# A change to a kernel

A Trainium2 kernel in raw Bass. Each change is traced through the code before it is run; then its result is given, and at the end why.

## The inputs

From the reference program:

~~~python
D_MODEL = 1024
BATCH = 1
SEQ = 1024
DEPTH = 2
CHUNK = 64
N_A_LAYERS = DEPTH // 2
N_B_LAYERS = DEPTH - N_A_LAYERS
GMLP_BLOCK = 128
GMLP_FFN = 4 * D_MODEL
GMLP_HALF = GMLP_FFN // 2
GMLP_GROUPS = 8
GMLP_GROUP_DIM = GMLP_HALF // GMLP_GROUPS
HEAD_DIM = 64
N_Q_HEADS = D_MODEL // HEAD_DIM
N_KV_HEADS = max(N_Q_HEADS // 8, 1)
Q_PER_KV = N_Q_HEADS // N_KV_HEADS
WINDOW = 128
WINDOW_CHUNKS = WINDOW // CHUNK
ROPE_THETA = 10000.0
D_FF = -(-8 * D_MODEL // (3 * 256)) * 256
EPS = 1e-6
MASK_VALUE = -1e30
kernel_name = "yoco_gmlp_swa_sink_hybrid"
_drawn_inputs = setup_inputs
def setup_inputs(seed: int = 0) -> dict:
    key = jax.random.key(seed)
    ks = jax.random.split(key, 24)
    f32 = jnp.float32
    nrm = lambda k, shape, sc: jax.random.normal(k, shape, f32) * sc
    gain = lambda k, shape: 1.0 + 0.02 * jax.random.normal(k, shape, f32)
    return {
        "x": jax.random.normal(ks[0], (BATCH, SEQ, D_MODEL), f32),
        "norm_mix_pre": gain(ks[1], (DEPTH, D_MODEL)),
        "norm_mix_post": gain(ks[2], (DEPTH, D_MODEL)),
        "norm_ffn_pre": gain(ks[3], (DEPTH, D_MODEL)),
        "norm_ffn_post": gain(ks[4], (DEPTH, D_MODEL)),
        "a_w_in": nrm(ks[5], (N_A_LAYERS, D_MODEL, GMLP_FFN), D_MODEL ** -0.5),
        "a_b_in": nrm(ks[6], (N_A_LAYERS, GMLP_FFN), 0.02),
        "a_ln_g": gain(ks[7], (N_A_LAYERS, GMLP_HALF)),
        "a_ln_b": nrm(ks[8], (N_A_LAYERS, GMLP_HALF), 0.02),
        "a_w_s": nrm(ks[9], (N_A_LAYERS, GMLP_GROUPS, GMLP_BLOCK, GMLP_BLOCK), GMLP_BLOCK ** -0.5),
        "a_b_s": gain(ks[10], (N_A_LAYERS, GMLP_GROUPS, GMLP_BLOCK)),
        "a_w_out": nrm(ks[11], (N_A_LAYERS, GMLP_HALF, D_MODEL), GMLP_HALF ** -0.5),
        "kv_norm": gain(ks[12], (D_MODEL,)),
        "w_kv": nrm(ks[13], (D_MODEL, 2 * N_KV_HEADS * HEAD_DIM), D_MODEL ** -0.5),
        "b_w_q": nrm(ks[14], (N_B_LAYERS, D_MODEL, N_Q_HEADS * HEAD_DIM), D_MODEL ** -0.5),
        "b_sinks": nrm(ks[15], (N_B_LAYERS, N_Q_HEADS), 1.0),
        "b_w_o": nrm(ks[16], (N_B_LAYERS, N_Q_HEADS * HEAD_DIM, D_MODEL), (N_Q_HEADS * HEAD_DIM) ** -0.5),
        "f_w_gate_up": nrm(ks[17], (DEPTH, D_MODEL, 2 * D_FF), D_MODEL ** -0.5),
        "f_w_down": nrm(ks[18], (DEPTH, D_FF, D_MODEL), D_FF ** -0.5),
    }
def setup_inputs(seed=0):
    import zlib
    import numpy as np
    out = dict(_drawn_inputs(seed))
    spreads = {}
    factors = {'norm_ffn_post': 3.617,
     'a_ln_g': 13.704,
     'a_ln_b': 13.962,
     'a_b_s': 12.205,
     'kv_norm': 18.281,
     'b_sinks': 64.0}
    for name, (base, spread) in spreads.items():
        noise = np.random.default_rng([zlib.crc32(name.encode()), seed]).standard_normal(out[name].shape)
        drawn = base * np.exp(spread * noise) if base else spread * noise
        out[name] = __import__('jax').numpy.asarray(drawn.astype(out[name].dtype))
    for name, factor in factors.items():
        out[name] = (out[name] * factor).astype(out[name].dtype)
    return out
~~~

## The kernel

This version passes the check below. Parts that the changes do not touch are left out, as marked.

~~~python
import numpy as np
import concourse.bass as bass
from concourse import mybir
from concourse.alu_op_type import AluOpType as ALU
F32 = mybir.dt.float32
F32R = mybir.dt.float32r
ACT = mybir.ActivationFunctionType
AX_X = mybir.AxisListType.X
ds = bass.ds
P = 128
D = 1024
S = 1024
KT = D // P
TT = S // P
HALF = 512
GMLP_FFN = 4 * D
GMLP_HALF = GMLP_FFN // 2
GROUPS = 8
PAIR = 2 * P
assert GMLP_HALF // GROUPS == PAIR
D_FF = -(-8 * D // (3 * 256)) * 256
HEAD = 64
CHUNK = 64
NCHUNK = S // CHUNK
SCALE = 1.0 / float(np.sqrt(HEAD))
EPS = 1e-6
GMLP_CHUNKS = GMLP_HALF // PAIR
FFN_CHUNKS = D_FF // PAIR
V_TILES = GMLP_HALF // P
Q_PAIRS = D // PAIR
G, U, W2 = 0, 1, 2
# ... lines 32 to 40 left out
DOWN_FFN0 = 2 * GMLP_CHUNKS
DOWN_O = DOWN_FFN0 + 2 * FFN_CHUNKS
DOWN_FFN1 = DOWN_O + 2 * Q_PAIRS
DOWN_END = DOWN_FFN1 + 2 * FFN_CHUNKS
# ... lines 45 to 51 stand in the diff
USE_FFN1 = (USE_O[0], USE_O[1] + Q_PAIRS // 2, USE_O[2] + Q_PAIRS // 2)
PROJ_V = 0
PROJ_KV = PROJ_V + 2 * V_TILES
PROJ_Q = PROJ_KV + 4
PROJ_END = PROJ_Q + 2 * (D // P)
TR_COLS = 1
TR_NORM = lambda n: TR_COLS + 2 * TT * n + (2 if n else 0)
TR_WS = TR_COLS + 2 * TT
O_ORDER = ((0, 0), (0, 1), (1, 0), (1, 1), (2, 0), (3, 0), (2, 1), (3, 1))
NKV = 2
NPAIR = 4
def wait_apart(eng, sem, value):
    eng.wait_ge(sem, value)
    eng.nop(nofuse=True)
def build_trunk(nc, x, norm_mix_pre, norm_mix_post, norm_ffn_pre, norm_ffn_post, a_w_in, a_b_in, a_ln_g,
                a_ln_b, a_w_s, a_b_s, a_w_out, kv_norm, w_kv, b_w_q, b_sinks, b_w_o, f_w_gate_up,
                f_w_down, rope_cos, rope_sin, out):
    KB = 1024
    place = {"at": -(-nc.sbuf_base // 64) * 64}
    def sb(name, shape, dtype=F32, at=None):
        size = int(np.prod(shape[1:])) * 4
        if at is None:
            at = place["at"]
            place["at"] = -(-(at + size) // 64) * 64
        t = nc.alloc_sbuf_tensor_at(name, list(shape), dtype, offset=at)
        return t
    here = lambda: place["at"]
    acc = sb("acc", [P, TT, D])
    XH = sb("XH", [P, KT, S], F32R)
# ... lines 81 to 86 stand in the diff
    raw = [sb(f"raw{s}", [P, 8 * PAIR]) for s in range(3)]
    at_hid = here()
    hidH = sb("hidH", [P, 2, HALF], F32R)
# ... lines 90 to 106 stand in the diff
    sink = sb("sink", [P, NKV, NPAIR])
    vmean = sb("vmean", [P, TT, 2])
# ... lines 109 to 114 left out
    neg_sink = sb("neg_sink", [P, NKV, NPAIR])
    a_neg = sb("a_neg", [P, NKV, NPAIR])
    a_off = sb("a_off", [P, NKV, NPAIR])
    a_snk = sb("a_snk", [P, NKV, NPAIR])
# ... lines 119 to 136 stand in the diff
    x_in = x.rearrange("a (m p) d -> (a m) p d", p=P)
    out_t = out.rearrange("a (m p) d -> (a m) p d", p=P)
# ... lines 139 to 141 left out
    sem = nc.alloc_semaphore
    loaded = [sem(f"loaded{s}") for s in range(3)]
    normed_v = sem("normed_v")
    w_ready = [sem(f"w_ready{s}") for s in range(3)]
    pool_step = sem("pool_step")
    proj_full = sem("proj_full")
    act_full = sem("act_full")
    act_ready = sem("act_ready")
    mul_full = sem("mul_full")
# ... lines 151 to 153 left out
    down_full = sem("down_full")
    down_added = sem("down_added")
    acc_zero = sem("acc_zero")
    tr_full = sem("tr_full")
    tr_hi = sem("tr_hi")
    tr_free = sem("tr_free")
# ... lines 160 to 173 left out
    ws_masked = sem("ws_masked")
    sink_loaded = sem("sink_loaded")
# ... lines 176 to 185 stand in the diff
    v_parked = sem("v_parked")
    v_stat = sem("v_stat")
    v_root = sem("v_root")
    ln_step = sem("ln_step")
    bias_done = sem("bias_done")
# ... lines 191 to 204 stand in the diff
    def f(ap):
        return ap.bitcast(F32)
    def in_tile(t, b):
        v = t[:, :].rearrange("p (k f) -> p k f", k=KT)
        return lambda k: v[:, k, b * P:(b + 1) * P]
    with nc.Block() as block:
        @block.sync
        def _(sp):
            def load_in(s, use, src, first=False):
                if not first:
                    sp.wait_ge(w_ready[s], use)
                sp.dma_start(raw[s][:, :].rearrange("p (k f) -> p k f", k=KT),
                             src.rearrange("(k p) f -> p k f", p=P)).then_inc(loaded[s], 16)
# ... lines 218 to 227 left out
            def norm_tile(n, m, par, more):
                if n:
                    sp.wait_ge(h_new, TT * (n - 1) + m + 1)
                    sp.dma_start(h_to[n][ds(m, 1)].rearrange("a p d -> (a p) d"), hout[:, par, :]).then_inc(h_stored[par], 16)
                else:
                    sp.wait_ge(rt_ready, m + 1)
                if more:
                    sp.dma_start(hin[:, par, :], h_from[n][ds(m + 2, 1)].rearrange("a p d -> (a p) d")).then_inc(h_loaded[par], 16)
            def norm(n, between=lambda: None):
# ... lines 237 to 242 left out
                for m in (TT - 2, TT - 1):
                    norm_tile(n, m, m % 2, False)
            def ffn(layer):
                use = (USE_FFN0, USE_FFN1)[layer]
                gu, down = f_w_gate_up[layer], f_w_down[layer]
                def chunk(c):
                    load_in(G, use[G] + c, gu[:, ds(c * PAIR, PAIR)])
                    load_in(U, use[U] + c, gu[:, ds(c * PAIR + D_FF, PAIR)])
                    load_down(use[W2] + c, down[ds(c * PAIR, PAIR), :])
                return chunk
            rows = sg[:, 0, 0:P]
            srcs = [norm_mix_pre[0], norm_mix_pre[1], norm_ffn_pre[0], norm_ffn_pre[1], kv_norm, a_b_in[0]]
            at = 0
            for src in srcs:
                r = src.rearrange("(k p) -> k p", p=P)
                sp.dma_start(rows[at:at + r.shape[0], :], r).then_inc(consts, 16)
# ... lines 259 to 286 left out
            def load_v(g):
                sp.dma_start(raw[U][:, :], v_dram[ds(g, 1)].rearrange("a p n -> (a p) n")).then_inc(loaded[U], 16)
                for e, src in enumerate((a_ln_g, a_ln_b)):
                    sp.dma_start(lngb[:, e, :], src[0:1, ds(g * PAIR, PAIR)].to_broadcast([P, PAIR])).then_inc(loaded[U], 16)
            sp.wait_ge(v_parked, 16 * GMLP_CHUNKS)
# ... lines 292 to 298 stand in the diff
            chunk(0)
            sp.wait_ge(prod_ready, 2 * 2 * GMLP_CHUNKS)
            norm_loads(1)
            norm(1)
            with sp.Fori(1, FFN_CHUNKS) as c:
                chunk(c)
            def load_q(s, use, j):
                sp.wait_ge(w_ready[s], use)
                for b in range(2):
                    for g in range(NKV):
                        dst = raw[s][:, :].rearrange("p (k b g f) -> p k b g f", k=KT, b=2, g=NKV)[:, :, b, g, :]
                        at = (g * 8 + j * 2 + b) * HEAD
                        src = b_w_q[0][:, at:at + HEAD].rearrange("(k p) f -> p k f", p=P)
# ... lines 312 to 325 left out
            def load_o(j):
                s = (W2, U)[j % 2]
                if j:
                    sp.wait_ge(w_ready[s], USE_O[s] + j // 2)
                else:
                    sp.wait_ge(q_done, 2 + 2 * (D // P))
                for g in range(NKV):
                    dst = raw[s][g * HEAD:(g + 1) * HEAD, :].rearrange("p (t n) -> p t n", t=2)
                    lo = g * 512 + j * 2 * HEAD
                    src = b_w_o[0][lo:lo + 2 * HEAD, :].rearrange("(t p) n -> p t n", p=HEAD)
# ... lines 336 to 346 stand in the diff
                chunk(c)
            for par in range(2):
                sp.wait_ge(h_stored[par], 16 * (TT // 2) * 3)
            norm_loads(4)
            norm(4)
            for par in range(2):
                sp.wait_ge(h_stored[par], 16 * (TT // 2) * 4)
        @block.gpsimd
        def _(pool):
            total = {"gain": 0, "split": 0}
            def body(i, rounds, uses):
                gains, done = KT * sum(u[3] is not None for u in uses), 0
                for n, (s, use, data, gain, free) in enumerate(uses):
                    pool.wait_ge(*data)
                    if gain is not None:
                        pool.nop(nofuse=True)
                        for k in range(KT):
                            r = raw[s][:, k * PAIR:(k + 1) * PAIR]
                            nc.gpsimd.tensor_scalar(r, r, cols[:, gain + k:gain + k + 1], 0.0, ALU.mult, ALU.add).then_inc(gain_step, 1)
                        done += KT
                        pool.wait_ge(gain_step, i * gains + (total["gain"] + done))
                    if free is not None:
                        pool.wait_ge(*free)
                    pool.nop(nofuse=True)
                    nc.gpsimd.tensor_scalar(WH[s][:, :], raw[s][:, :], 1.0, 0.0, ALU.mult, ALU.add).then_inc(split_step, 1)
                    pool.wait_ge(split_step, i * len(uses) + (total["split"] + n + 1))
                    nc.gpsimd.tensor_tensor(WL[s][:, :], raw[s][:, :], f(WH[s][:, :]), ALU.subtract).then_inc(w_ready[s], 1)
                total["gain"] += gains * rounds
                total["split"] += len(uses) * rounds
# ... lines 376 to 379 left out
            def zero_acc(n):
                for m in range(TT):
                    pool.wait_ge(tr_full, TR_NORM(n) + 2 * m + 2)
                    nc.gpsimd.memset(acc[:, m, :], 0.0).then_inc(acc_zero, 1)
            pool.wait_ge(tr_free, 1)
# ... lines 385 to 387 left out
            with pool.Fori(0, V_TILES // 4 - 1) as i:
                body(i, V_TILES // 4 - 1, [(s, i + 1, (loaded[s], i * 16 + 32), gm, (proj_full, i * 8 + v))
# ... lines 390 to 400 stand in the diff
            loads_q = (loads_kv[0] + 1, loads_kv[1], loads_kv[2])
            loads_o = (loads_q[0] + 2 * Q_PAIRS, loads_q[1] + 2 * Q_PAIRS, loads_q[2])
            loads_ffn1 = (loads_o[0], loads_o[1] + Q_PAIRS, loads_o[2] + Q_PAIRS)
            def ffn(layer, n, before):
                use, loads = ((USE_FFN0, loads_ffn0), (USE_FFN1, loads_ffn1))[layer]
# ... lines 406 to 416 left out
            body(0, 1, [(G, USE_KV[G], (loaded[G], 16 * (loads_kv[G] + 1)), GAIN_KV, (act_full, end_ffn0))])
            for j in range(Q_PAIRS):
                s = (U, G)[j % 2]
# ... lines 420 to 463 stand in the diff
        def _(pe):
            def pair3(dst, wh, wl, xh, xl, first, last):
                nc.tensor.matmul(dst, wh, xh, start=first, stop=False)
                nc.tensor.matmul(dst, wh, xl, start=False, stop=False)
                return nc.tensor.matmul(dst, wl, xh, start=False, stop=last)
            def project(dst, s, tile, b, half):
                wh, wl = tile(WH[s], b), tile(WL[s], b)
                for k in range(KT):
                    t = slice(half * HALF, (half + 1) * HALF)
                    mm = pair3(dst, wh(k), wl(k), XH[:, k, t], XL[:, k, t], k == 0, k == KT - 1)
                return mm
            def down(n, half_of_x=None, x_pair=None, s=W2, between=lambda: None):
                for m in range(4):
                    for o in range(2):
# ... lines 478 to 480 left out
                        dst = bank[4 + q % 2][:, :]
                        for t in range(2):
                            if x_pair is None:
                                lh, ll = hidH[:, t, m * P:(m + 1) * P], hidL[:, t, m * P:(m + 1) * P]
                            else:
                                tok = slice(half_of_x * HALF + m * P, half_of_x * HALF + (m + 1) * P)
# ... lines 487 to 494 left out
            def transposes(src, dst):
                for q in range(4):
                    mm = nc.tensor.transpose(dst[:, q * P:(q + 1) * P], src[:, q * P:(q + 1) * P], ident[:, :])
                return mm
            def norm_tile(n, m):
                pe.wait_ge(rt_ready, m + (TT * n + 1))
                for q in range(2):
                    before = m * 2 + TR_NORM(n) + q - 1
                    pe.wait_ge(tr_free, max(before, TR_COLS))
                    transposes(acc[:, m, q * HALF:(q + 1) * HALF], bank[6 + q]).then_inc(tr_full, 1)
            def x_ready(n, half):
                pe.wait_ge(tr_free, TR_NORM(n) + TT * (half + 1))
            def stage_ins(stage, half, s, full, first_bank, after=lambda b: None):
                free = act_ready if first_bank == 0 else prod_ready
                for b in range(2):
                    if not (isinstance(stage, int) and stage == 0):
                        pe.wait_ge(free, stage * 2 + (b - 1))
                    project(bank[first_bank + b][:, :], s, in_tile, b, half).then_inc(full, 1)
                    after(b)
            def hidden_ready(stage):
# ... lines 515 to 531 stand in the diff
                base, dbase = STAGE_FFN[layer], (DOWN_FFN0, DOWN_FFN1)[layer]
                n = 2 * layer + 1
                for h in range(2):
                    st = c * 2 + (base + h)
                    with_norm = first and h == 0
                    if h == 0:
                        pe.wait_ge(w_ready[G], c + (use[G] + 1))
# ... lines 539 to 546 left out
            def down_step(stage, n, use, c, h):
                hidden_ready(stage)
                if h == 1:
                    pe.wait_ge(w_ready[W2], c + (use[W2] + 1))
                down(n)
            def gmlp_chunk(g, first):
                for h in range(2):
                    st = g * 2 + h
                    if h == 0:
                        pe.wait_ge(w_ready[G], g + (USE_GMLP[G] + 1))
                    stage_ins(st, h, G, act_full, 0)
# ... lines 558 to 564 stand in the diff
            nc.tensor.transpose(bank[6][:, 0:NCOLS], sg[0:NCOLS, 0, 0:P], ident[0:NCOLS, 0:NCOLS]).then_inc(tr_full, 1)
            for m in range(TT // 2):
                norm_tile(0, m)
# ... lines 568 to 613 left out
            def last_down(stage, n, norm):
# ... lines 615 to 618 left out
                if norm < 4:
                    for m in range(2 if norm == 2 else 0, TT // 2):
                        norm_tile(norm, m)
                    x_ready(norm, 0)
            last_down(STAGE_FFN[0] - 1, DOWN_FFN0 - 1, 1)
# ... lines 624 to 697 stand in the diff
                attend(m * 2 + 1, 1)
            attend(NCHUNK, 0)
            attend(NCHUNK + 1, 1)
            pe.wait_ge(o_lo, NKV * NCHUNK)
# ... lines 702 to 715 left out
        def _(act):
# ... lines 717 to 751 left out
            def last_steps(n):
                if n:
                    act.wait_ge(down_added, DOWN_BANKS * DOWN_BEFORE_NORM[n])
# ... lines 755 to 757 left out
                if n < 4:
                    norm_step(n, TT, 0, False, True, True)
# ... lines 760 to 769 stand in the diff
                if not (first and q < 2):
                    act.wait_ge(vtr_full, idx - 1)
                act.nop(nofuse=True)
                nc.scalar.activation(sg[:, q % 2, :], bank[q % 4][:, :], ACT.Gelu_apprx_tanh,
                                     bias=cols[:, ds(i * 4 + (BIAS_IN + V_TILES + 2 * (q // 4) + q % 2), 1)]).then_inc(v_act, 1)
# ... lines 775 to 795 left out
            def gmlp(g, first):
                for h in range(2):
                    stage(g * 2 + h, ACT.Gelu_apprx_tanh, lambda b: cols[:, ds(g * 2 + (BIAS_IN + b), 1)], first and h == 0)
# ... lines 799 to 816 left out
            def plain_and_rotated(r, full, src):
                e = r % 2
                act.wait_ge(proj_full, full)
                if r >= 2:
                    act.wait_ge(q_done, r - 1)
                nc.scalar.activation(qplain[e], src[:, :], ACT.Copy)
                for q in range(4):
                    a, b = q * 32, (q ^ 1) * 32
                    op = nc.scalar.activation(qrot[e][a:a + 32, :], src[b:b + 32, :], ACT.Copy)
# ... lines 826 to 839 stand in the diff
                first = isinstance(n, int) and n == 0
                act.wait_ge(s_max, u * 3 + 3)
                if not first:
                    act.wait_ge(p_full, u - 1)
                lo = CHUNK if first else 0
                nc.scalar.activation(a_snk[:, kv, :], a_off[:, kv, :], ACT.Exp)
                for j in range(NPAIR):
# ... lines 847 to 858 stand in the diff
                r = slice(kv * HEAD, (kv + 1) * HEAD)
                nc.scalar.activation(XH[r, :, ds(n * CHUNK, CHUNK)],
                                     bank[2 + kv][r, :].rearrange("p (t c) -> p t c", t=KT), ACT.Copy).then_inc(o_hi, 1)
            def attend(n):
# ... lines 863 to 875 stand in the diff
                attend(n)
            attend(NCHUNK)
            attend(NCHUNK + 1)
            act.wait_ge(down_added, DOWN_BANKS * (DOWN_BEFORE_NORM[3] - 2))
# ... lines 880 to 883 left out
        def _(dve):
# ... lines 885 to 895 left out
            def norm_step(n, k, par, has1, has2, has3, down=None):
# ... lines 897 to 910 left out
                if two:
                    src = (hout if post else hin)[:, 1 - par, :]
# ... lines 913 to 915 left out
                if one:
# ... lines 917 to 922 left out
                    dve.wait_ge(h_loaded[par], H_LOADS[n] + (k - par) * 8 + 16)
                    if n > 1 or not isinstance(k, int) or k > 1:
                        dve.wait_ge(h_stored[par], (k - par) * 8 + 16 * (TT // 2) * (n - 1))
                    dve.wait_ge(scaled, k + (TT * (n - 1) + 1))
                    nc.vector.tensor_tensor(hout[:, par, :], hin[:, par, :], a, ALU.add).then_inc(h_new, 1)
                    piece(3)
# ... lines 929 to 935 stand in the diff
            def first_step(n, k, down=None):
                norm_step(n, k, k % 2, True, k > 0, k > 1, down)
# ... lines 938 to 944 left out
            dve.wait_ge(tr_full, 1)
            nc.vector.tensor_copy(cols[:, :], bank[6][:, 0:NCOLS]).then_inc(tr_free, 1)
            for k in range(4):
                first_step(0, k)
            last_steps(0)
# ... lines 950 to 958 stand in the diff
                dve.wait_ge(vtr_full, idx + 1)
                h, b = (q // 2) % 2, q % 2
                if q % 4 == 0 and not (first and q == 0):
                    dve.wait_ge(v_parked, i * 32 + 4 * q)
                src = bank[6 + q % 2][:, :].rearrange("p (m d) -> p m d", m=4)
# ... lines 964 to 980 left out
            def layer_norm(g):
                dve.wait_ge(loaded[U], g * 48 + 48)
                for m in range(TT):
                    op = nc.vector.tensor_scalar(vg[:, m, :], vg[:, m, :], vmean[:, m, 0:1], vrstd[:, m:m + 1],
                                                 ALU.subtract, ALU.mult)
                op.then_inc(ln_step, 1)
                dve.wait_ge(ln_step, g * 2 + 1)
# ... lines 988 to 994 stand in the diff
            def gmlp(g, first):
                for h in range(2):
                    st = g * 2 + h
                    if not (first and h == 0):
                        add_down(g * 2 + (h - 1), half=1 - h)
                    for b in range(2):
                        dve.wait_ge(mul_full, st * 2 + (b + 1))
                        mixed = bank[2 + b][:, :].rearrange("p (m i) -> p m i", m=4)
                        nc.vector.tensor_tensor(mixed, mixed, bs[:, ds(g, 1), :].to_broadcast([P, 4, P]), ALU.add).then_inc(bias_done, 1)
                        dve.wait_ge(bias_done, st * 2 + (b + 1))
                        dve.wait_ge(act_ready, st * 2 + (b + 1))
                        nc.vector.tensor_tensor(sg[:, b, :], bank[2 + b][:, :], sg[:, b, :], ALU.mult).then_inc(prod_ready, 1)
                    for b in range(2):
                        hidden_lo(st, b)
# ... lines 1009 to 1018 left out
            def ffn(layer, zeroed):
# ... lines 1020 to 1039 left out
                chunk(FFN_CHUNKS - 1, False, last=True)
                for k in (2, 3):
# ... lines 1042 to 1060 stand in the diff
                dve.wait_ge(s_full, u + 1)
                sc = bank[kv][:, :].rearrange("p (j m) -> p j m", j=NPAIR)[:, :, lo:P]
                nc.vector.reduce_max(a_max[:, kv, :], sc, AX_X).then_inc(s_max, 1)
                dve.wait_ge(s_max, u * 3 + 1)
                nc.vector.scalar_tensor_tensor(out=a_neg[:, kv, :], in0=a_max[:, kv, :], scalar=-SCALE, in1=neg_sink[:, kv, :],
                                               op0=ALU.mult, op1=ALU.min).then_inc(s_max, 1)
                dve.wait_ge(s_max, u * 3 + 2)
                nc.vector.tensor_tensor(a_off[:, kv, :], sink[:, kv, :], a_neg[:, kv, :], ALU.add).then_inc(s_max, 1)
            def normalise(n, kv):
                u = n * NKV + kv
                dve.wait_ge(s_exp, u + 1)
                nc.vector.tensor_tensor(a_den[:, kv, :], a_sum[:, kv, :], a_snk[:, kv, :], ALU.add).then_inc(s_norm, 1)
                dve.wait_ge(s_norm, u * 3 + 1)
# ... lines 1074 to 1083 stand in the diff
                nc.vector.tensor_tensor(XL[r, :, ds(n * CHUNK, CHUNK)], bank[2 + kv][r, :].rearrange("p (t c) -> p t c", t=KT),
                                        f(XH[r, :, ds(n * CHUNK, CHUNK)]), ALU.subtract).then_inc(o_lo, 1)
            def attend(n):
                known = isinstance(n, int)
                for kv in range(NKV):
                    if not known or n < NCHUNK:
                        maxima(n, kv)
# ... lines 1091 to 1098 stand in the diff
            nc.vector.tensor_scalar(neg_sink[:, :, :], sink[:, :, :], -1.0, None, ALU.mult)
            for kv in range(NKV):
                nc.vector.memset(prob[kv][:, :, 0:CHUNK], 0.0)
# ... lines 1102 to 1118 left out
def rope_tables():
    pos = np.arange(S, dtype=np.float32)
    inv = (np.float32(1.0) / (np.float32(10000.0) ** (np.arange(0, HEAD, 2, dtype=np.float32) / np.float32(HEAD)))).astype(np.float32)
# ... lines 1122 to 1140 left out
~~~

## The check

Each version is built for the chip and then run in the instruction-level simulator with its race detector on. The run must end, and the outputs must be finite and agree with the reference within bounds. A version can fail by a data race, a semaphore race, a deadlock, NaN or inf, wrong values, a read of memory that it has not written, or a refusal by the build. The simulator fills memory that was never written with NaN and refuses most reads of bytes that still belong to an earlier tile. The race detector takes semaphore waits and drains, with what follows from them, as order. Queue order serves between TensorE's matmuls and transposes, except in the row-tile case below; on another engine it does not order a compute instruction's write after an earlier compute instruction's read, whatever the distance. It also counts as data races, when nothing orders them, two engines on one PSUM bank and 32-partition quadrant, reads included; two matmuls from different row tiles of one tiling mode into one bank and quadrant; and two Pool instructions in which different Q7 cores both read or both write the same 16 partitions, the cores being counted from each operand's start partition. A wait on an engine's compute instruction covers its earlier compute instructions. Most reads of SBUF or PSUM bytes last written under another tensor's name are refused, padding included.

## Change 1, to the kernel above

~~~diff
--- before.py
+++ after.py
@@ -45,7 +45,7 @@
 DOWN_BANKS = 8
 USE_V = (0, None, 0)
 USE_GMLP = (V_TILES // 4, 0, V_TILES // 4)
-USE_FFN0 = (USE_GMLP[0] + GMLP_CHUNKS, GMLP_CHUNKS, USE_GMLP[2] + GMLP_CHUNKS)
+USE_FFN0 = (USE_GMLP[0] + GMLP_CHUNKS, 0, USE_GMLP[2] + GMLP_CHUNKS)
 USE_KV = tuple(u + FFN_CHUNKS for u in USE_FFN0)
 USE_Q = (USE_KV[0] + 1, USE_KV[1], USE_KV[2])
 USE_O = (USE_Q[0] + Q_PAIRS // 2, USE_Q[1] + Q_PAIRS // 2, USE_Q[2])
@@ -81,6 +81,9 @@
     XL = sb("XL", [P, KT, S], F32R)
     at_w = here()
     WH = [sb(f"WH{s}", [P, 8 * PAIR], F32R) for s in range(3)]
+    prob = [sb(f"prob{k}", [P, NPAIR, P], at=at_w + 2 * KB * k) for k in range(NKV)]
+    pT = [sb(f"pT{k}", [P, HALF], at=at_w + 4 * KB + 2 * KB * k) for k in range(NKV)]
+    vn = sb("vn", [P, TT, PAIR], at=at_w + 8 * KB)
     cosT = sb("cosT", [P, S], at=at_w + 16 * KB)
     sinT = sb("sinT", [P, S], at=at_w + 20 * KB)
     WL = [sb(f"WL{s}", [P, 8 * PAIR], F32R) for s in range(3)]
@@ -90,17 +93,17 @@
     hidL = sb("hidL", [P, 2, HALF], F32R)
     stats = sb("stats", [P, TT, V_TILES, 6], at=at_hid)
     vshift = sb("vshift", [P, TT, P], at=at_hid)
+    kz1 = sb("kz1", [P, S], at=at_hid + 4 * KB)
     sg = sb("sg", [P, 2, HALF])
     junk = sb("junk", [P, D])
     gpost = sb("gpost", [P, D])
     at_e = here()
     hin = sb("hin", [P, 2, D])
     hout = sb("hout", [P, 2, D])
-    wsH = sb("wsH", [P, GROUPS, P], F32R, at=at_e)
-    wsL = sb("wsL", [P, GROUPS, P], F32R, at=at_e + 4 * KB)
+    wsT = sb("wsT", [P, GROUPS, P], at=at_e)
     bs = sb("bs", [P, GROUPS, P], at=at_e + 8 * KB)
     lngb = sb("lngb", [P, 2, PAIR], at=at_e + 12 * KB)
-    kT = sb("kT", [P, S], at=at_e)
+    kz = [sb("kz0", [P, S], at=at_e), kz1]
     vt = sb("vt", [P, TT, P], at=at_e + 4 * KB)
     ident = sb("ident", [P, P])
     cols = sb("cols", [P, NCOLS])
@@ -119,18 +122,9 @@
     a_sum = sb("a_sum", [P, NKV, NPAIR])
     a_den = sb("a_den", [P, NKV, NPAIR])
     a_inv = sb("a_inv", [P, NKV, NPAIR])
-    qcH = [WH[1][:, e * 1024:e * 1024 + 512].rearrange("p (t c) -> p t c", t=KT) for e in range(2)]
-    qcL = [WL[1][:, e * 1024:e * 1024 + 512].rearrange("p (t c) -> p t c", t=KT) for e in range(2)]
-    kcH = [WH[1][:, e * 1024 + 512:e * 1024 + 640] for e in range(2)]
-    kcL = [WL[1][:, e * 1024 + 512:e * 1024 + 640] for e in range(2)]
-    vcH = [WH[1][:, e * 1024 + 640:e * 1024 + 768] for e in range(2)]
-    vcL = [WL[1][:, e * 1024 + 640:e * 1024 + 768] for e in range(2)]
-    pTH = [WH[0][:, k * HALF:(k + 1) * HALF] for k in range(NKV)]
-    pTL = [WL[0][:, k * HALF:(k + 1) * HALF] for k in range(NKV)]
-    prob = [raw[0][:, k * HALF:(k + 1) * HALF].rearrange("p (j m) -> p j m", j=NPAIR) for k in range(NKV)]
     qplain = [raw[2][:, e * 1024:e * 1024 + 512] for e in range(2)]
     qrot = [raw[2][:, e * 1024 + 512:(e + 1) * 1024] for e in range(2)]
-    qT = acc
+    qT = acc[:, :, :].rearrange("p m n -> p (m n)")
     bank = [nc.alloc_psum_tensor(f"bank{b}", [P, HALF], F32) for b in range(8)]
     h_dram = [nc.dram_tensor(f"h{n}", [TT, P, D], F32, kind="Internal").ap() for n in range(1, 4)]
     v_dram = nc.dram_tensor("v_park", [GMLP_CHUNKS, P, TT * PAIR], F32, kind="Internal").ap()
@@ -176,10 +170,6 @@
     bs_loaded = sem("bs_loaded")
     gain_step = sem("gain_step")
     split_step = sem("split_step")
-    q_prep_hi = sem("q_prep_hi")
-    q_prep = sem("q_prep")
-    v_prep_hi = sem("v_prep_hi")
-    v_prep = sem("v_prep")
     v_act = sem("v_act")
     vtr_full = sem("vtr_full")
     vtr_free = sem("vtr_free")
@@ -191,14 +181,14 @@
     q_copied = sem("q_copied")
     rope_step = sem("rope_step")
     q_done = sem("q_done")
+    vT_copied = sem("vT_copied")
     v_copied = sem("v_copied")
     s_full = sem("s_full")
     s_max = sem("s_max")
     s_exp = sem("s_exp")
     s_norm = sem("s_norm")
     p_full = sem("p_full")
-    p_hi = sem("p_hi")
-    p_lo = sem("p_lo")
+    p_copied = sem("p_copied")
     o_full = sem("o_full")
     o_hi = sem("o_hi")
     o_lo = sem("o_lo")
@@ -292,7 +282,7 @@
             load_v(0)
             with sp.Fori(1, GMLP_CHUNKS) as g:
                 load_in(G, g + USE_GMLP[G], w_in[:, ds(g * PAIR, PAIR)])
-                sp.wait_ge(w_ready[U], g)
+                sp.wait_ge(normed_v, g)
                 load_v(g)
                 load_down(g + USE_GMLP[W2], a_w_out[0, ds(g * PAIR, PAIR), :])
             chunk = ffn(0)
@@ -336,11 +326,9 @@
                     sp.dma_start(dst, src).then_inc(loaded[s], 16)
             for j in range(Q_PAIRS):
                 load_o(j)
-            sp.wait_ge(v_prep, NCHUNK)
+            sp.wait_ge(o_full, NKV * NCHUNK)
             norm_loads(3)
             chunk = ffn(1)
-            sp.wait_ge(s_norm, 3 * NKV * NCHUNK)
-            sp.wait_ge(p_full, NKV * NCHUNK)
             chunk(0)
             norm(3)
             with sp.Fori(1, FFN_CHUNKS) as c:
@@ -390,11 +378,10 @@
                                            for s, v in ((G, 4), (W2, 8))])
             def gmlp(g, frees):
                 return [(G, g + USE_GMLP[G], (loaded[G], (g + USE_GMLP[G]) * 16 + 16), gm, frees[0]),
-                        (U, g, (normed_v, g + 1), None, frees[1]),
-                        (W2, g + USE_GMLP[W2], (loaded[W2], (g + USE_GMLP[W2]) * 16 + 16), None, frees[2])]
-            body(0, 1, gmlp(0, ((proj_full, 2 * V_TILES - 4), None, (proj_full, 2 * V_TILES))))
+                        (W2, g + USE_GMLP[W2], (loaded[W2], (g + USE_GMLP[W2]) * 16 + 16), None, frees[1])]
+            body(0, 1, gmlp(0, ((proj_full, 2 * V_TILES - 4), (proj_full, 2 * V_TILES))))
             with pool.Fori(0, GMLP_CHUNKS - 1) as i:
-                body(i, GMLP_CHUNKS - 1, gmlp(i + 1, ((act_full, i * 4 + 4), (mul_full, i * 4 + 4),
+                body(i, GMLP_CHUNKS - 1, gmlp(i + 1, ((act_full, i * 4 + 4),
                                                       (down_full, i * 2 * DOWN_BANKS + 2 * DOWN_BANKS))))
             loads_ffn0 = (USE_FFN0[G], 3 * GMLP_CHUNKS, USE_FFN0[W2])
             loads_kv = tuple(n + FFN_CHUNKS for n in loads_ffn0)
@@ -420,44 +407,9 @@
                 free = (mul_full, end_ffn0) if j == 0 else (proj_full, PROJ_Q + 4 * (j - 1))
                 body(0, 1, [(s, USE_Q[s] + j // 2, (loaded[s], 16 * (loads_q[s] + 4 * (j // 2 + 1))), GAIN_MIX[1], free)])
             pool.wait_ge(q_done, 2 + 2 * (D // P))
-            pool.wait_ge(v_copied, 2)
-            def prepare_q(n, par):
-                if not isinstance(n, int) or n > 1:
-                    wait_apart(pool, s_full, n * NKV - NKV)
-                first = isinstance(n, int) and n == 0
-                keys = slice(CHUNK if first else 0, P)
-                parts = [(kcH[par][:, keys], kcL[par][:, keys], kT[:, 0:CHUNK] if first else kT[:, ds(n * CHUNK - CHUNK, P)]),
-                         (qcH[par], qcL[par], qT[:, :, ds(n * CHUNK, CHUNK)])]
-                for hi, lo, src in parts:
-                    op = nc.gpsimd.tensor_copy(hi, src)
-                op.then_inc(q_prep_hi, 1)
-                wait_apart(pool, q_prep_hi, n + 1)
-                for hi, lo, src in parts:
-                    op = nc.gpsimd.tensor_tensor(lo, src, f(hi), ALU.subtract)
-                op.then_inc(q_prep, 1)
-            def prepare_v(n, par, m):
-                if not isinstance(n, int) or n > 1:
-                    wait_apart(pool, o_full, n * NKV - NKV)
-                src = (vshift, vt)[par][:, ds(m, 1), :].rearrange("p a n -> p (a n)")
-                nc.gpsimd.tensor_copy(vcH[par], src).then_inc(v_prep_hi, 1)
-                wait_apart(pool, v_prep_hi, n + 1)
-                nc.gpsimd.tensor_tensor(vcL[par], src, f(vcH[par]), ALU.subtract).then_inc(v_prep, 1)
-            prepare_q(0, 0)
-            prepare_q(1, 1)
-            prepare_v(0, 0, 0)
-            prepare_q(2, 0)
-            prepare_v(1, 1, 0)
-            with pool.Fori(1, NCHUNK // 2 - 1) as m:
-                prepare_q(m * 2 + 1, 1)
-                prepare_v(m * 2, 0, m)
-                prepare_q(m * 2 + 2, 0)
-                prepare_v(m * 2 + 1, 1, m)
-            prepare_q(NCHUNK - 1, 1)
-            for n in (NCHUNK - 2, NCHUNK - 1):
-                prepare_v(n, n % 2, n // 2)
             for j in range(Q_PAIRS):
                 s = (W2, U)[j % 2]
-                free = (o_full, NKV * NCHUNK) if j == 1 else (down_full, DOWN_BANKS * (DOWN_O + 2 * max(j - 1, 0)))
+                free = (proj_full, PROJ_Q + 12) if j == 1 else (down_full, DOWN_BANKS * (DOWN_O + 2 * max(j - 1, 0)))
                 body(0, 1, [(s, USE_O[s] + j // 2, (loaded[s], 16 * (loads_o[s] + 2 * (j // 2 + 1))), None, free)])
             ffn(1, 3, ((o_full, NKV * NCHUNK), (down_full, DOWN_BANKS * DOWN_FFN1), (down_full, DOWN_BANKS * (DOWN_FFN1 - 1))))
         @block.tensor
@@ -515,17 +467,14 @@
                 pe.wait_ge(hid_hi, stage * 2 + 2)
                 pe.wait_ge(hid_lo, stage * 2 + 2)
             def mix(stage, group, half):
-                v = lambda t: t[:, :].rearrange("p (m d) -> p m d", m=TT)
-                vh, vl = v(WH[U]), v(WL[U])
-                wg = lambda t: t[:, ds(group, 1), :].rearrange("p a i -> p (a i)")
+                wg = wsT[:, ds(group, 1), :].rearrange("p a i -> p (a i)")
                 for b in range(2):
                     if not (isinstance(stage, int) and stage == 0):
                         pe.wait_ge(prod_ready, stage * 2 + (b - 1))
                     for q in range(4):
                         m = half * 4 + q
                         dst = bank[2 + b][:, q * P:(q + 1) * P]
-                        d = slice(b * P, (b + 1) * P)
-                        mm = pair3(dst, vh[:, m, d], vl[:, m, d], wg(wsH), wg(wsL), True, True)
+                        mm = nc.tensor.matmul(dst, vn[:, m, b * P:(b + 1) * P], wg, start=True, stop=True)
                     mm.then_inc(mul_full, 1)
             def ffn_chunk(layer, c, first):
                 use = (USE_FFN0, USE_FFN1)[layer]
@@ -558,7 +507,7 @@
                     if not (first and h == 0):
                         down_step(g * 2 + (h - 1), g * 2 + (h - 1), USE_GMLP, g, h)
                     if h == 0:
-                        pe.wait_ge(w_ready[U], g + 1)
+                        pe.wait_ge(normed_v, g + 1)
                     mix(st, g, h)
             pe.wait_ge(consts, 16 * 6)
             pe.wait_ge(ident_done, 1)
@@ -624,74 +573,72 @@
             ffn(0, 1)
             last_down(STAGE_FFN[1] - 1, DOWN_O - 1, 2)
             pe.wait_ge(w_ready[G], USE_KV[G] + 1)
-            wv = [t[:, :].rearrange("p (k f) -> p k f", k=KT) for t in (WH[G], WL[G])]
             for h in range(2):
                 if h:
                     x_ready(2, 1)
-                project(bank[h][:, :], G, in_tile, 0, h).then_inc(proj_full, 1)
-                if h == 0:
-                    norm_tile(2, 4)
-                for q in range(4):
-                    tok = slice((h * 4 + q) * P, (h * 4 + q + 1) * P)
-                    dst = bank[2 + h][:, q * P:(q + 1) * P]
-                    for k in range(KT):
-                        nc.tensor.matmul(dst, XH[:, k, tok], wv[0][:, k, P:PAIR], start=(k == 0), stop=False)
-                        nc.tensor.matmul(dst, XH[:, k, tok], wv[1][:, k, P:PAIR], start=False, stop=False)
-                        mm = nc.tensor.matmul(dst, XL[:, k, tok], wv[0][:, k, P:PAIR], start=False, stop=(k == KT - 1))
-                mm.then_inc(proj_full, 1)
-                if h == 0:
-                    for m in range(5, TT):
-                        norm_tile(2, m)
+                for b in range(2):
+                    project(bank[2 * b + h][:, :], G, in_tile, b, h).then_inc(proj_full, 1)
+                    if h == 0:
+                        for m in (4 + 2 * b, 5 + 2 * b):
+                            norm_tile(2, m)
             for j in range(Q_PAIRS):
                 s = (U, G)[j % 2]
                 pe.wait_ge(w_ready[s], USE_Q[s] + j // 2 + 1)
-                for b in range(2):
-                    for h in range(2):
-                        q = 4 * j + 2 * b + h
+                for h in range(2):
+                    for b in range(2):
+                        q = 4 * j + 2 * h + b
                         if q in (2, 3):
-                            pe.wait_ge(v_copied, q - 1)
+                            pe.wait_ge(vT_copied, q - 1)
                         else:
                             pe.wait_ge(q_copied, q + 1 if q < 2 else q - 1)
-                        project(bank[2 * b + h][:, :], s, in_tile, b, h).then_inc(proj_full, 1)
-            def scores(n, par, kv):
+                        project(bank[2 * h + b][:, :], s, in_tile, b, h).then_inc(proj_full, 1)
+                        if q == 1:
+                            for half in range(2):
+                                pe.wait_ge(vT_copied, half + 1)
+                                transposes(sg[:, half, :], bank[6 + half]).then_inc(vtr_full, 1)
+            def scores(n, kv):
                 u = n * NKV + kv
-                if kv == 0:
-                    pe.wait_ge(q_prep, n + 1)
                 first = isinstance(n, int) and n == 0
                 if not first:
                     pe.wait_ge(s_exp, u - 1)
-                rows = slice(kv * HEAD, (kv + 1) * HEAD)
-                keys = slice(CHUNK if first else 0, P)
+                lo = CHUNK if first else 0
+                keys = slice(0, CHUNK) if first else ds(n * CHUNK - CHUNK, P)
                 for j in range(NPAIR):
-                    q = slice(2 * j, 2 * j + 2)
-                    dst = bank[kv][:, j * P + keys.start:(j + 1) * P]
-                    mm = pair3(dst, qcH[par][rows, q, :], qcL[par][rows, q, :], kcH[par][rows, keys], kcL[par][rows, keys], True, True)
+                    mm = nc.tensor.matmul(bank[kv][:, j * P + lo:(j + 1) * P], qT[:, ds(n * KT * CHUNK + j * P, P)],
+                                          kz[kv][:, keys], start=True, stop=True)
                 mm.then_inc(s_full, 1)
             def probs_back(n, kv):
                 u = n * NKV + kv
                 pe.wait_ge(s_norm, u * 3 + 3)
                 if not (isinstance(n, int) and n == 0):
-                    pe.wait_ge(p_lo, u - 1)
+                    pe.wait_ge(p_copied, u - 1)
                 for j in range(NPAIR):
                     mm = nc.tensor.transpose(bank[6 + kv][:, j * P:(j + 1) * P], prob[kv][:, j, :], ident[:, :])
                 mm.then_inc(p_full, 1)
             def values(n, par, kv):
                 u = n * NKV + kv
-                pe.wait_ge(v_prep, n + 1)
-                pe.wait_ge(p_lo, u + 1)
+                pe.wait_ge(p_copied, u + 1)
                 if not (isinstance(n, int) and n == 0):
                     pe.wait_ge(o_lo, u - 1)
-                pair3(bank[2 + kv][:, :], vcH[par], vcL[par], pTH[kv], pTL[kv], True, True).then_inc(o_full, 1)
+                m = (n - par) // 2 if isinstance(n, int) else None
+                tile = (vshift, vt)[par]
+                v = tile[:, m, :] if m is not None else tile[:, :, :].rearrange("p m d -> p (m d)")[:, ds(n * CHUNK - par * CHUNK, P)]
+                nc.tensor.matmul(bank[2 + kv][:, :], v, pT[kv][:, :], start=True, stop=True).then_inc(o_full, 1)
             def attend(n, par):
                 known = isinstance(n, int)
                 for kv in range(NKV):
                     if not known or n < NCHUNK:
-                        scores(n, par, kv)
+                        scores(n, kv)
                     if not known or n >= 2:
                         values(n - 2, par, kv)
                     if not known or 1 <= n <= NCHUNK:
                         probs_back(n - 1, kv)
-            for n in range(4):
+            pe.wait_ge(q_done, 2 + 2 * (D // P) - 2)
+            pe.wait_ge(v_copied, 2)
+            for n in range(2):
+                attend(n, n % 2)
+            pe.wait_ge(q_done, 2 + 2 * (D // P))
+            for n in range(2, 4):
                 attend(n, n % 2)
             with pe.Fori(2, NCHUNK // 2) as m:
                 attend(m * 2, 0)
@@ -760,10 +707,6 @@
                     norm_step(n, TT + 1, 1, False, False, True)
             first_steps(0, range(4))
             last_steps(0)
-            for q in range(2):
-                act.wait_ge(tr_full, TR_WS + q + 1)
-                nc.scalar.activation(wsH[:, 4 * q:4 * q + 4, :], bank[6 + q][:, :].rearrange("p (g i) -> p g i", g=4),
-                                     ACT.Copy).then_inc(tr_hi, 1)
             def v_gelu(i, q, first):
                 idx = i * 8 + q
                 act.wait_ge(proj_full, idx + 1)
@@ -826,14 +769,17 @@
                 op.then_inc(q_copied, 1)
             for h in range(2):
                 plain_and_rotated(h, PROJ_KV + 2 * h + 1, bank[h])
+                act.wait_ge(proj_full, PROJ_KV + 2 * h + 2)
+                nc.scalar.activation(sg[:, h, :], bank[2 + h][:, :], ACT.Copy).then_inc(vT_copied, 1)
+            plain_and_rotated(2, PROJ_Q + 1, bank[0])
             for h in range(2):
-                act.wait_ge(proj_full, PROJ_KV + 2 + 2 * h)
-                src = bank[2 + h][:, :].rearrange("p (m d) -> p m d", m=4)
+                act.wait_ge(vtr_full, 2 * V_TILES + h + 1)
+                src = bank[6 + h][:, :].rearrange("p (m d) -> p m d", m=4)
                 after = min(4, TT - 1 - 4 * h)
                 nc.scalar.activation(vshift[CHUNK:P, 4 * h:4 * h + 4, :], src[0:CHUNK], ACT.Copy)
                 nc.scalar.activation(vshift[0:CHUNK, 4 * h + 1:4 * h + 1 + after, :], src[CHUNK:P, 0:after, :], ACT.Copy)
                 nc.scalar.activation(vt[:, 4 * h:4 * h + 4, :], src, ACT.Copy).then_inc(v_copied, 1)
-            for q in range(2 * (D // P)):
+            for q in range(1, 2 * (D // P)):
                 plain_and_rotated(2 + q, PROJ_Q + q + 1, bank[q % 4])
             def exps(n, kv):
                 u = n * NKV + kv
@@ -847,12 +793,12 @@
                     op = nc.scalar.activation(prob[kv][:, j, lo:P], bank[kv][:, j * P + lo:(j + 1) * P], ACT.Exp,
                                               bias=a_neg[:, kv, j:j + 1], scale=SCALE, accum_out=a_sum[:, kv, j:j + 1])
                 op.then_inc(s_exp, 1)
-            def p_split(n, kv):
+            def p_copy(n, kv):
                 u = n * NKV + kv
                 act.wait_ge(p_full, u + 1)
                 if not (isinstance(n, int) and n == 0):
                     act.wait_ge(o_full, u - 1)
-                nc.scalar.activation(pTH[kv], bank[6 + kv][:, :], ACT.Copy).then_inc(p_hi, 1)
+                nc.scalar.activation(pT[kv][:, :], bank[6 + kv][:, :], ACT.Copy).then_inc(p_copied, 1)
             def o_split(n, kv):
                 u = n * NKV + kv
                 wait_apart(act, o_full, u + 1)
@@ -863,13 +809,12 @@
                 known = isinstance(n, int)
                 for kv in range(NKV):
                     if not known or 1 <= n <= NCHUNK:
-                        p_split(n - 1, kv)
+                        p_copy(n - 1, kv)
                     if not known or n < NCHUNK:
                         exps(n, kv)
                     before = n - 2 + kv
                     if not known or 0 <= before < NCHUNK:
                         o_split(before, 1 - kv)
-            act.wait_ge(q_done, 2 + 2 * (D // P))
             attend(0)
             attend(1)
             with act.Fori(2, NCHUNK) as n:
@@ -929,7 +874,7 @@
                 if has3 and pre:
                     m = k - 2
                     for q in range(2):
-                        dve.wait_ge(tr_hi, m * 2 + (TR_NORM(n) + q))
+                        dve.wait_ge(tr_hi, m * 2 + (2 * TT * n + q + 1))
                         nc.vector.tensor_tensor(XL[:, 4 * q:4 * q + 4, ds(m * P, P)],
                                                 bank[6 + q][:, :].rearrange("p (k t) -> p k t", k=4),
                                                 f(XH[:, 4 * q:4 * q + 4, ds(m * P, P)]), ALU.subtract).then_inc(tr_free, 1)
@@ -950,9 +895,8 @@
             dve.wait_ge(ws_loaded, 16)
             nc.vector.memset(gpost[0:CHUNK, :].rearrange("p (g j) -> p g j", g=GROUPS)[:, :, CHUNK:P], 0.0).then_inc(ws_masked, 1)
             for q in range(2):
-                dve.wait_ge(tr_hi, TR_WS + q)
-                nc.vector.tensor_tensor(wsL[:, 4 * q:4 * q + 4, :], bank[6 + q][:, :].rearrange("p (g i) -> p g i", g=4),
-                                        f(wsH[:, 4 * q:4 * q + 4, :]), ALU.subtract).then_inc(tr_free, 1)
+                dve.wait_ge(tr_full, TR_WS + q + 1)
+                nc.vector.tensor_copy(wsT[:, 4 * q:4 * q + 4, :], bank[6 + q][:, :].rearrange("p (g i) -> p g i", g=4)).then_inc(tr_free, 1)
             vg = raw[U][:, :].rearrange("p (m d) -> p m d", m=TT)
             def v_copy(i, q, first):
                 idx = i * 8 + q
@@ -988,7 +932,9 @@
                 lg = lambda e: lngb[:, e:e + 1, :].to_broadcast([P, TT, PAIR])
                 nc.vector.tensor_tensor(vg, vg, lg(0), ALU.mult).then_inc(ln_step, 1)
                 dve.wait_ge(ln_step, g * 2 + 2)
-                nc.vector.tensor_tensor(vg, vg, lg(1), ALU.add).then_inc(normed_v, 1)
+                if not isinstance(g, int):
+                    dve.wait_ge(mul_full, g * 4)
+                nc.vector.tensor_tensor(vn[:, :, :], vg, lg(1), ALU.add).then_inc(normed_v, 1)
             def hidden_lo(st, b):
                 dve.wait_ge(hid_hi, st * 2 + (b + 1))
                 nc.vector.tensor_tensor(hidL[:, b, :], sg[:, b, :], f(hidH[:, b, :]), ALU.subtract).then_inc(hid_lo, 1)
@@ -1042,19 +988,28 @@
                     first_step(n, k, (dbase + 2 * FFN_CHUNKS - 1, 4 * (k - 2)))
                 last_steps(n)
             ffn(0, 2 * TT)
-            def rotate(r, e, dst, half):
+            def rotate(r, e, dsts, half):
                 t = slice(half * HALF, (half + 1) * HALF)
                 dve.wait_ge(q_copied, r + 1)
                 nc.vector.tensor_tensor(qplain[e], qplain[e], cosT[:, t], ALU.mult)
                 nc.vector.tensor_tensor(qrot[e], qrot[e], sinT[:, t], ALU.mult).then_inc(rope_step, 1)
                 dve.wait_ge(rope_step, r + 1)
-                nc.vector.tensor_tensor(dst, qplain[e], qrot[e], ALU.add).then_inc(q_done, 1)
+                for rows, dst in dsts:
+                    by_chunk = lambda a: a[rows, :].rearrange("p (n c) -> p n c", c=CHUNK)
+                    op = nc.vector.tensor_tensor(dst, by_chunk(qplain[e]), by_chunk(qrot[e]), ALU.add)
+                op.then_inc(q_done, 1)
             nc.vector.memset(vshift[0:CHUNK, 0, :], 0.0)
+            for g in range(NKV):
+                nc.vector.memset(kz[g][(1 - g) * HEAD:(2 - g) * HEAD, :], 0.0)
             dve.wait_ge(rope_loaded, 32)
             for h in range(2):
-                rotate(h, h, kT[:, h * HALF:(h + 1) * HALF], h)
+                rows = [slice(g * HEAD, (g + 1) * HEAD) for g in range(NKV)]
+                rotate(h, h, [(rows[g], kz[g][rows[g], h * HALF:(h + 1) * HALF].rearrange("p (n c) -> p n c", c=CHUNK))
+                              for g in range(NKV)], h)
+            q_by_chunk = qT.rearrange("p (n t c) -> p n t c", n=NCHUNK, t=KT)
             for q in range(2 * (D // P)):
-                rotate(2 + q, q % 2, qT[:, q // 2, (q % 2) * HALF:(q % 2 + 1) * HALF], q % 2)
+                h, tile = (q // 2) % 2, 2 * (q // 4) + q % 2
+                rotate(2 + q, q % 2, [(slice(0, P), q_by_chunk[:, h * NCHUNK // 2:(h + 1) * NCHUNK // 2, tile, :])], h)
             def maxima(n, kv):
                 u = n * NKV + kv
                 lo = CHUNK if isinstance(n, int) and n == 0 else 0
@@ -1074,10 +1029,7 @@
                 nc.vector.reciprocal(a_inv[:, kv, :], a_den[:, kv, :]).then_inc(s_norm, 1)
                 dve.wait_ge(s_norm, u * 3 + 2)
                 inv = a_inv[:, kv, :].unsqueeze(2).to_broadcast([P, NPAIR, P])
-                nc.vector.tensor_tensor(prob[kv], prob[kv], inv, ALU.mult).then_inc(s_norm, 1)
-            def p_rest(n, kv):
-                dve.wait_ge(p_hi, n * NKV + (kv + 1))
-                nc.vector.tensor_tensor(pTL[kv], bank[6 + kv][:, :], f(pTH[kv]), ALU.subtract).then_inc(p_lo, 1)
+                nc.vector.tensor_tensor(prob[kv][:, :, :], prob[kv][:, :, :], inv, ALU.mult).then_inc(s_norm, 1)
             def o_rest(n, kv):
                 dve.wait_ge(o_hi, n * NKV + (kv + 1))
                 r = slice(kv * HEAD, (kv + 1) * HEAD)
@@ -1091,8 +1043,6 @@
                     before = n - 1 + kv
                     if not known or 0 <= before < NCHUNK:
                         normalise(before, 1 - kv)
-                    if not known or 1 <= n <= NCHUNK:
-                        p_rest(n - 1, kv)
                     if not known or n >= 2:
                         o_rest(n - 2, kv)
             dve.wait_ge(sink_loaded, 16 * 4)
~~~

### Trace

1. Hunks in order.
   - `USE_FFN0[U]` goes from `GMLP_CHUNKS` to 0.
   - New tiles `prob`, `pT` and `vn` lie over WH0 and WH1. `kz1` lies over hidL. `wsT` and `kz0` lie at `at_e`.
   - The chunk-prep views go, and `qT` becomes flat.
   - The `q_prep*`, `v_prep*`, `p_hi` and `p_lo` semaphores go. `vT_copied` and `p_copied` arrive.
   - SP waits `normed_v` in place of `w_ready[U]` in the gMLP loop. Its waits before FFN1 change.
   - Pool drops the U split in gMLP and all attention preparation. The `free` of `load_o` for j=1 changes.
   - PE: `mix` uses `vn` and `wsT` in single fp32 matmuls. PE: The Q unit order changes, V is transposed through banks 6 and 7, and scores and values become single matmuls.
   - ACT: `wsH` is gone, `sg` takes V, and `p_copy` replaces `p_split`.
   - DVE: the `tr_hi` target changes, `wsT` is copied, `vn` is written after a `mul_full` wait, `rotate` writes lists of destinations, and `p_rest` is gone.

2. Overlay sizes. WH0 is 8·256·4 = 8 KiB at `at_w`. `prob0` and `prob1` take 0-4 KiB and `pT0` and `pT1` take 4-8 KiB. `vn` is 8·256·4 = 8 KiB at +8 KiB, exactly WH1. `cosT` starts at 16 KiB, in WH2. hidH is 2·512·4 = 4 KiB, so `kz1` (4 KiB) at +4 KiB is exactly hidL, clear of `vshift` in hidH. Nothing overflows.

3. Does the `tr_hi` renumbering hold? ACT no longer adds the two `wsH` increments. The wait was `m*2 + TR_NORM(n)+q`; for n=0 that is 1+q, and for n=1 it is 19+q. The new target is 2·8·n+q+1: 1+q and 17+q. The difference for n≥1 is exactly the two removed increments. `tr_free` still receives two from DVE for `wsT`, as `TR_NORM` needs. This closes.

4. `wsT`: DVE writes both halves after `tr_full` reaches TR_WS+1 and TR_WS+2, and `normed_v` later on the same engine covers those copies before PE reads. A wait on an engine's compute instruction covers its earlier compute instructions, so this closes.

5. Who guards `vn`? DVE writes it for g after `dve.wait_ge(mul_full, g * 4)`. For g=1 that is 4, all of chunk 0's mixes. For g=7 it is 28, the mixes of stages 12 and 13. PE reads after `pe.wait_ge(normed_v, g + 1)`. The order of `layer_norm` and `gmlp` calls on DVE is in left-out lines, so no deadlock can be asserted.

6. Who guards raw[U]? In the gMLP loop, `sp.wait_ge(normed_v, g)` precedes `load_v(g)`. g=1 waits 1, g=4 waits 4, g=7 waits 7. Each value means the preceding layer norm has finished reading `vg`, which is raw[U]. The loop itself is sound.

7. After the loop SP goes straight to `chunk = ffn(0)` and `chunk(0)`. The call is `load_in(U, use[U] + c, ...)` with `use[U] = 0` and c=0, and `load_in` does `sp.wait_ge(w_ready[s], use)`, that is `w_ready[U] >= 0`. That is met at once. Previously it was 8, which meant Pool had finished with the eighth normalised block. For c=1 the wait is 1, correct for FFN use. Only the first load lacks cover.

8. Could another wait on SP supply the eighth `normed_v`? Just before, `load_down` for g=7 waits `w_ready[W2] >= 4+7 = 11`, Pool's W2 split of g=6. `load_in(G, ...)` in `chunk(0)` waits `w_ready[G] >= 4+8 = 12`, Pool's G split for g=7. Pool now has G and W2 only in the body. That G split waited on its own loaded[G] and `(act_full, i*4+4)` with i=6, or 28.

9. What does `act_full` 28 imply? PE reached `stage_ins` of stage 13. Before it PE had passed `pe.wait_ge(normed_v, 7)` and mix 12. Mix 12 waits `prod_ready` only to 24, stage 11. `stage_ins` 13 waits `act_ready` to 26, ACT's stage 12. None needs layer norm 7. Moreover the last add of layer norm 7 waits for `mul_full` 28, produced by mix 13, which PE issues after `stage_ins` 13. So `normed_v` 8 cannot be in the history of `w_ready[G]` 12 by this path.

10. Is even `load_v(7)` itself ordered before the FFN load? SP never waits on loaded[U]; DVE does, with `g * 48 + 48` = 384. The same-queue position gives nothing: the Trainium skill, DMA: Bandwidth & Descriptors, states that two DMAs through the same engine are not ordered and that the completion semaphore is the ordering available. So the FFN0 U weights are written to raw[U] unordered against the last `v_dram` load into raw[U] and against DVE's subtract, multiply and add on `vg`. The next line, `sp.wait_ge(prod_ready, 2 * 2 * GMLP_CHUNKS)`, is 32 but comes after `chunk(0)`.

11. Side effect on the semaphore: the FFN load adds 16 to loaded[U] while DVE may still wait for 384 from 24 V and gain loads. An unrelated increment could then help meet it. The data write precedes its own increment, so the memory conflict is reached earlier than this one.

12. Pool's count for FFN0 U, `loads_ffn0[U] = 3*GMLP_CHUNKS`, is 24 loads, still right.

13. WH0 in attention: the DVE memset of `prob` follows the last `rotate`, whose `q_copied` follows the last projection, so the weights of Q j=3 in G are dead. FFN1's G split waits `o_full` 32. Closes.

14. `load_o` j=1 splits U after `proj_full` PROJ_Q+12; the last Q use of U is j=2, units 8-11, so 12 is right. PE waits for all of `q_done` before n=2.

15. Scores at n=0 and 1 read `qT` chunks 0 and 1, in half 0. `q_done` at 2+16-2 = 16 covers q=13, the last half-0 unit (h = (q//2)%2, q=12 and 13). The later wait of 18 is only for half 1. The zeroed `kz` rows make the 128-row contraction pick one group, and DVE wrote them earlier. Closes.

16. `pT` reuse: ACT waits `o_full` u-1 before rewriting the same kv buffer, whose last reader is unit u-2, the (u-1)-th. Bank 6+kv is guarded by `p_copied` u-1. Closes.

17. Weighing: the attention rewrite traces clean where printed. The FFN0 U load has no order against the last V block in raw[U] on any schedule. The forecast is a data race on raw[U], with the `loaded[U]` semaphore mix-up second.

Verdict before the run: it fails with a data race (chance of passing: 5 in 100).

### Result

The version was refused by the build.

~~~text
AssertionError: a register-held lhsT / LDWEIGHTS address is not supported with float32 operands
  line 415, in build_trunk: @block.tensor
  line 644, in _: attend(m * 2, 0)
  line 631, in attend: scores(n, kv)
  line 607, in scores: mm = nc.tensor.matmul(bank[kv][:, j * P + lo:(j + 1) * P], qT[:, ds(n * KT * CHUNK + j * P, P)],
~~~

## Trying a fix

The build refuses `scores` at its line 607, called from `attend(m * 2, 0)` at line 644. That call sits in `pe.Fori(2, NCHUNK // 2)`, so n is a register and the fp32 lhsT `qT[:, ds(n * KT * CHUNK + j * P, P)]` has a register-held address. The change set this off by reading `qT` directly, where fixed F32R staging slices served before. `values` repeats the slip with `ds(n * CHUNK - par * CHUNK, P)`. A repair can give both lhsT operands constant addresses; unrolling the PE loop in Python does so without restoring the staging. Separately, steps 7 to 10 hold: `USE_FFN0[U]` = 0 lets `chunk(0)` overwrite raw[U] unordered against the eighth layer norm. SP needs a wait for `normed_v` 8.

~~~diff
--- before.py
+++ after.py
@@ -286,4 +286,5 @@
                 load_v(g)
                 load_down(g + USE_GMLP[W2], a_w_out[0, ds(g * PAIR, PAIR), :])
+            sp.wait_ge(normed_v, GMLP_CHUNKS)
             chunk = ffn(0)
             chunk(0)
@@ -641,5 +642,5 @@
             for n in range(2, 4):
                 attend(n, n % 2)
-            with pe.Fori(2, NCHUNK // 2) as m:
+            for m in range(2, NCHUNK // 2):
                 attend(m * 2, 0)
                 attend(m * 2 + 1, 1)
~~~

With m from 2 to 7 as Python integers, chunks 4 to 15 get constant lhsT addresses in `scores` and `values`, and every wait keeps its value. The `normed_v` wait of 8 orders the FFN0 load after the last read of raw[U]; it needs loads already issued and `mul_full` 28, not the FFN0 load, so it should not deadlock. The remaining risk is a hidden race or count in left-out lines, chiefly the FFN0 `free` of U over `vn` and the order of `layer_norm` calls. Chance of passing: 77 in 100.

The patched version passed the check.

The run confirms that the build accepts both matmuls with constant addresses and that the check finds no fault; the patched version was not run on a chip. The patch cures the refusal and gives up only the rolled PE loop. The forecast's "chunks 4 to 15" holds for `scores`; in `values` the unrolled loop covers chunks 2 to 13. No run tested the `normed_v` hunk alone.

## Why change 1 failed

The rule comes from the build's message: a float32 lhsT must start at an address fixed at build time. Before the change the stationary operands were `qcH[par]`, `qcL[par]`, `vcH[par]` and `vcL[par]`, whose addresses depend only on the Python value `par`. Pool copies read the register offsets. The message names only lhsT. In `mix` the moving operand `wg` starts at `ds(group, 1)`, which is register-held if PE runs the gMLP chunks in a `Fori` loop; the calls of `gmlp_chunk` are in left-out lines.

On a chip. The build refuses this version, so no program exists and nothing reaches a chip.

The trace in hindsight. Step 15 went wrong. It checked ordering and the zeroed `kz` rows for "Scores at n=0 and 1", then closed; the loop over `m` was never traced. It did not ask whether lhsT may have a register-held start in F32. Step 17 ("the attention rewrite traces clean where printed") rested on that. Step 16 is about `pT` and bank reuse alone, and its counts hold. The `ds(...)` in both matmuls' second argument, the F32 type of `acc`, `vshift` and `vt`, and the removal of the `par`-indexed copies were all printed.

Steps 7 to 10 name a second fault, and their counts hold. No run shows whether the race detector reports it, since the build refused the version without the wait. The patched version does not have it: `sp.wait_ge(normed_v, GMLP_CHUNKS)` stands before `chunk(0)`. Step 17 ranked this run-time fault without placing a build refusal before it.

To carry over. When a change removes fixed staging copies and lets a float32 matmul read its source directly, check whether the lhsT start is held in a register inside a `Fori` loop. Trace one looped call as well as the unrolled ones.
